# A change to a kernel

A Trainium2 kernel in raw Bass for eight cores. Each change is traced through the code before it is run; then its result is given, and at the end why.

## The inputs

From the reference program:

~~~python
D_MODEL = 1024
BATCH = 8
SEQ = 2048
DEPTH = 2
DEC_BATCH = 128
DEC_SEQ = 8
PAST_LEN = 16384
PAGE_SIZE = 128
H_A = 4
DV_A = D_MODEL // 2 // H_A
DK_A = DV_A // 2
GLA_LOWRANK = 16
GLA_TAU = 16.0
H_B = 4
DV_B = D_MODEL // 2 // H_B
DK_B = 128
H_C = 4
DK_C = D_MODEL // H_C
DV_C = 2 * DK_C
D_FF = ((8 * D_MODEL // 3 + 127) // 128) * 128
CHUNK = 64
ROPE_BASE = 10000.0
EPS = 1e-6
N_EVEN = (DEPTH + 1) // 2
N_ODD = DEPTH // 2
EVEN_SPLITS = (H_A * DK_A, H_A * DK_A, H_A * DV_A, H_A * DV_A, GLA_LOWRANK, H_B * DK_B, H_B * DK_B, H_B * DV_B, H_B * DV_B)
EVEN_IN = sum(EVEN_SPLITS)
ODD_SPLITS = (H_C * DK_C, H_C * DK_C, H_C * DV_C, H_C * DV_C)
ODD_IN = sum(ODD_SPLITS)
kernel_name = 'hybrid_gla_hgrn2_retnet_macaron_decode_step'
def setup_inputs(seed: int = 0) -> dict:
    key = jax.random.key(seed)
    ks = jax.random.split(key, 20)
    def nrm(k, shape, scale):
        return jax.random.normal(k, shape, jnp.float32) * scale
    return {
        'x_prompt': nrm(ks[0], (BATCH, SEQ, D_MODEL), 1.0),
        'x_sample': nrm(ks[1], (DEC_BATCH, DEC_SEQ, D_MODEL), 1.0),
        'state_gla': nrm(ks[2], (N_EVEN, DEC_BATCH, H_A, DK_A, DV_A), 0.5),
        'state_hgrn': nrm(ks[3], (N_EVEN, DEC_BATCH, H_B, DK_B, DV_B), 0.5),
        'state_ret': nrm(ks[4], (N_ODD, DEC_BATCH, H_C, DK_C, DV_C), 0.5),
        'norm_w': 1.0 + nrm(ks[5], (DEPTH, 6, D_MODEL), 0.05),
        'ffn_w_gate': nrm(ks[6], (DEPTH, 2, D_MODEL, D_FF), D_MODEL ** -0.5),
        'ffn_w_up': nrm(ks[7], (DEPTH, 2, D_MODEL, D_FF), D_MODEL ** -0.5),
        'ffn_w_down': nrm(ks[8], (DEPTH, 2, D_FF, D_MODEL), D_FF ** -0.5),
        'even_w_in': nrm(ks[9], (N_EVEN, D_MODEL, EVEN_IN), D_MODEL ** -0.5),
        'gla_w_gate2': nrm(ks[10], (N_EVEN, GLA_LOWRANK, H_A * DK_A), GLA_LOWRANK ** -0.5),
        'gla_b_gate': nrm(ks[11], (N_EVEN, H_A * DK_A), 0.1),
        'gla_norm_w': 1.0 + nrm(ks[12], (N_EVEN, DV_A), 0.05),
        'hgrn_lb_table': nrm(ks[13], (DEPTH + 1, H_B * DK_B), 0.5),
        'hgrn_norm_w': 1.0 + nrm(ks[14], (N_EVEN, DV_B), 0.05),
        'even_w_out': nrm(ks[15], (N_EVEN, H_A * DV_A + H_B * DV_B, D_MODEL), (H_A * DV_A + H_B * DV_B) ** -0.5),
        'odd_w_in': nrm(ks[16], (N_ODD, D_MODEL, ODD_IN), D_MODEL ** -0.5),
        'ret_norm_w': 1.0 + nrm(ks[17], (N_ODD, DV_C), 0.05),
        'odd_w_out': nrm(ks[18], (N_ODD, H_C * DV_C, D_MODEL), (H_C * DV_C) ** -0.5),
    }
~~~

## The kernel

This version passes the check below. Parts that the changes do not touch are left out, as marked.

~~~python
import numpy as np
import concourse.bass as bass
import concourse.mybir as mybir
from concourse.bass_utils import run_bass_kernel_spmd
F32, BF16 = mybir.dt.float32, mybir.dt.bfloat16
AF = mybir.ActivationFunctionType
ALU = mybir.AluOpType
D = 1024
NTOK = 2176
DFF = 2816
PAST = 16384
EPS = 1e-6
NCORE = 8
GAMMA = [1.0 - 2.0 ** (-5.0 - h) for h in range(4)]
BLOCKS = [[[0, 1, 16], [2, 3, 4]], [[5, 6, 7], [8, 9, 10]], [[11, 12, 13], [14, 15]]]
NB = 384
SAMPLE = 16
NWS = 10
NWD = 8
NE = 6
LAG = 7
NS0 = 3
def block_of(g, t):
    return 0 if t in BLOCKS[g][0] else 1
def cols_of(g, t):
    i = BLOCKS[g][block_of(g, t)].index(t)
    return slice(i * 128, (i + 1) * 128)
def width(g, b):
    return 128 * len(BLOCKS[g][b])
def late_width(g, b):
    return width(g, b) + 128 * (((g, b) == (2, 1)) - ((g, b) == (0, 0)))
def width_at(g, b, l, late):
    return late_width(g, b) if l and late else width(g, b)
def attn_tiles(g, b):
    return sorted(BLOCKS[g][b], key=lambda t: (t != SAMPLE, t))
def tiles_of(g):
    return BLOCKS[g][0] + BLOCKS[g][1]
def norm_before(g, l, i):
    if i > 0:
        return (g, l, i - 1)
    return (g, 0, 5) if l else None
def summed(g, l, i):
    return i in (1, 5)
def weave(mains, steps):
    steps = list(steps)
    for m in mains:
        yield m
        if steps:
            yield from steps.pop(0)
    for s in steps:
        yield from s
MAINS = ("er", "ev", "eqb", "eq", "ek", "eg", "ox", "og", "ov")
def make_order():
    order = []
    add = order.append
    def squares(g, l, i, b, kc):
        return ("sq", g, l, i, b, kc)
    def apply(g, l, i, b, kcs):
        return [("ap", g, l, i, b, kc) for kc in kcs]
    def pre_norm(g, l, i, b):
        return [[("st", g, l, i, b)], apply(g, l, i, b, range(4)), apply(g, l, i, b, range(4, 8))]
    def norms(g, l, i, b):
        steps = [[("st", g, l, i, b)]]
        if (l, i) == (1, 5):
            steps += [apply(g, l, i, b, range(4)), apply(g, l, i, b, range(4, 8)) + [("yout", g, b)]]
            if g < 2:
                steps += [[("xin", g + 1, b)], [squares(g + 1, 0, 0, b, kc) for kc in range(8)]] + pre_norm(g + 1, 0, 0, b)
            return steps
        nxt = (g, 1, 0) if i == 5 else (g, l, i + 1)
        for k0 in range(0, 8, 2):
            steps.append([x for kc in (k0, k0 + 1) for x in (("ap", g, l, i, b, kc), squares(*nxt, b, kc))])
        return steps + pre_norm(*nxt, b)
    def ffn(g, l, f, steps, lag=LAG):
        def gu(j, b):
            return ("gu", g, l, f, j, b)
        def dn(m, b):
            units = [("dn", g, l, f, m, b), squares(g, l, 4 * f + 1, b, m)]
            return units + [("xpre", g + 1, b)] if (l, f, m) == (1, 1, 7) and g < 2 else units
        order.extend(weave([gu(j, 0) for j in range(lag)], steps))
        for j in range(lag, 22):
            order.extend([gu(j, 0), gu(j - lag, 1)])
        for m in range(8):
            order.extend(dn(m, 0))
            if m < lag:
                add(gu(22 - lag + m, 1))
        chain = norms(g, l, 4 * f + 1, 0)
        for m in range(8):
            order.extend(dn(m, 1))
            if chain:
                order.extend(chain.pop(0))
        for c in chain:
            order.extend(c)
        return norms(g, l, 4 * f + 1, 1)
    def outproj(g, l, steps=()):
        order.extend(x for y in weave([[("op", g, l, m, 0), squares(g, l, 3, 0, m)] for m in range(8)], [[s] for s in steps]) for x in y)
        chain = norms(g, l, 3, 0)
        for m in range(8):
            order.extend([("op", g, l, m, 1), squares(g, l, 3, 1, m)])
            if chain:
                order.extend(chain.pop(0))
        for c in chain:
            order.extend(c)
        return norms(g, l, 3, 1)
    def gla_proj(g, b):
        tiles = BLOCKS[g][b]
        values = [[("ev", g, 0, t)] for t in tiles]
        values[-2].append(("eg", g, 0, 0, b))
        values[-1].append(("eg", g, 0, 1, b))
        gates = [[("er", g, h, b)] for h in range(4)]
        gates[0].append(("et", g, 0, 0, b))
        gates[1].append(("et", g, 0, 1, b))
        return [[("elr", g, b)]] + values + gates + [[(k, g, c, b)] for c in range(2) for k in ("eq", "ek")]
    def hgrn_proj(g, b):
        mains = [[("eg", g, 1, c, b)] for c in range(4)] + [[("ev", g, 1, t)] for t in BLOCKS[g][b]]
        mains += [[("eqb", g, c, b)] for c in range(4)] + [[("er", g, h, b)] for h in range(4, 8)]
        for c in range(4):
            mains[c + 1].append(("ef", g, c, b))
            mains[c + 2].append(("et", g, 1, c, b))
            mains[c + 3].append(("ey", g, c, b))
            mains[max(c + 4, len(mains) - 6 + c)].append(("em", g, c, b))
        return mains
    def even_attn(g, mx, b):
        steps = []
        tiles = attn_tiles(g, b)
        for n, t in enumerate(tiles):
            steps.append([("ea", g, mx, t)])
            steps.append([("eb", g, mx, t)] + ([("ez", g, mx, t)] if t < SAMPLE else []))
            if n and tiles[n - 1] < SAMPLE:
                steps[-2].append(("ec", g, mx, tiles[n - 1]))
        steps.append([("ec", g, mx, tiles[-1])])
        if g == 2 and b == 1:
            steps[-1].append(("estore", g, mx))
        return steps
    def with_states(g, l, seq):
# ... lines 135 to 138 left out
        for j in range(16):
            units += [[("os", g, p, j, 0)] + ([("on", g, p, j + 1)] if j < 15 else []), [("os", g, p, j, 1)]]
        mains = sum(1 for u in seq if u[0] in MAINS) - 3
        out, n, done = [], 0, 0
# ... lines 143 to 170 left out
    def even(g, steps):
        before, seq = steps, []
        for b in range(2):
            for mx, proj in enumerate((gla_proj, hgrn_proj)):
                seq.extend(x for y in weave(proj(g, b), [[c] for c in before]) for x in y)
                before = even_attn(g, mx, b)
        order.extend(with_states(g, 0, seq) if g else with_even_states(seq))
        return before
    def odd_proj(g, h, b):
        mains = ([[("ox", g, h, w, v, b)] for w in range(2) for v in range(2)]
                 + [[("ov", g, h, t)] for t in BLOCKS[g][b]] + [[("og", g, h, d, b)] for d in range(4)])
        mains[2].insert(0, ("orot", g, h, 0, b))
        mains[5].insert(0, ("orot", g, h, 1, b))
        return mains
# ... lines 185 to 203 left out
        before, seq = steps, []
# ... lines 205 to 218 left out
    order.extend(squares(0, 0, 0, 0, kc) for kc in range(8))
# ... lines 220 to 259 left out
def wd_of(u):
    return ("dn",) + u[1:5] if u[0] == "dn" else None
class Plan:
    RINGS = {"A": (0, 1), "B": (2, 3), "C": (4, 5), "F": (0, 1, 2)}
    @staticmethod
    def rings(u):
        if u[0] == "gu":
            return "AB"
        if u[0] == "dn":
            return "C"
        if u[0] in ("er", "elr", "eg", "eqb", "eq", "ek", "ev", "og", "ox", "ov", "op"):
            return "F"
        return ""
    def __init__(self):
        self.order = make_order()
        self.ws, self.ws_end = [], {}
        self.ws_place, self.bank = {}, {}
        turn = {r: 0 for r in self.RINGS}
        for u in self.order:
            for c in ws_of(u):
                if c not in self.ws_place:
# ... lines 281 to 287 left out
class Sig:
    def __init__(self, nc, name, known, step):
        self.sem, self.known, self.step, self.n, self.at = nc.alloc_semaphore(name), known, step, 0, {}
    def tick(self, key):
        self.n += self.step
        self.at[key] = self.n
        return self.sem, self.step
    def value(self, key):
        return self.known[key] if self.known is not None else self.step
class Eng:
    def __init__(self, e):
        self.e, self.seen = e, {}
    def wait_ge(self, sig, key):
        v = sig.value(key)
        if self.seen.get(sig, 0) < v:
            self.seen[sig] = v
            self.e.wait_ge(sig.sem, v)
def _consts():
# ... lines 306 to 308 left out
    pos = np.concatenate([np.arange(2048), np.tile(PAST + np.arange(8), 16)]).astype(np.float32)
# ... lines 310 to 341 left out
CONST_SHAPES = dict(ident=[128, 128], ones=[128, 128], rope=[128, 2, NTOK], mask0=[128, 2, 128],
                    scanm=[128, 2, NB], epsr=[3, 4, 2, 128], dmt=[128, 4, 2, 128], dkc=[128, 4, 2], bm=[128, 16],
                    hm=[128, 2])
IN_SHAPES = dict(
# ... lines 346 to 350 left out
OUT_SHAPES = dict(yT=[D, NTOK], gla_p=[4, 64, 128], hgrn_p=[4, 128, 128], ret_p=[4, 256, 512],
                  gla_s=[16, 4, 64, 128], hgrn_s=[16, 4, 128, 128], ret_s=[16, 4, 256, 512])
def build(known=None):
    nc = bass.Bass("TRN2", target_bir_lowering=False)
    P = Plan()
    dr = {}
    for k, shp in IN_SHAPES.items():
        dr[k] = nc.dram_tensor(k, shp, F32, kind="ExternalInput").ap()
    for k, shp in CONST_SHAPES.items():
        dr[k] = nc.dram_tensor("c_" + k, shp, F32, kind="ExternalInput").ap()
    for k, shp in OUT_SHAPES.items():
        dr[k] = nc.dram_tensor(k, shp, F32, kind="ExternalOutput").ap()
    scr_ret = nc.dram_tensor("scr_ret", [4, 256, 512], F32, kind="Internal").ap()
    pk_x = nc.dram_tensor("pk_x", [128, 8, 128], F32, kind="Internal").ap()
    pk_q = nc.dram_tensor("pk_q", [4, 128, 2, 128], BF16, kind="Internal").ap()
    pk_v = nc.dram_tensor("pk_v", [4, 128, 512], BF16, kind="Internal").ap()
    pk_k = nc.dram_tensor("pk_k", [4, 128, 256], BF16, kind="Internal").ap()
    pk_g = nc.dram_tensor("pk_g", [4, 128, 4, 128], BF16, kind="Internal").ap()
    pk_o = nc.dram_tensor("pk_o", [4, 128, 512], F32, kind="Internal").ap()
    pk_h = nc.dram_tensor("pk_h", [2, 128, 4, 128], BF16, kind="Internal").ap()
    def sb(name, shape, dt):
        return nc.alloc_sbuf_tensor(name, shape, dt)
    X = [sb("X%d" % b, [128, 8, NB], F32) for b in range(2)]
    XN = [sb("XN%d" % b, [128, 8, NB], BF16) for b in range(2)]
    HB = [sb("HB%d" % b, [128, 22, NB], BF16) for b in range(2)]
    YB = [sb("YB%d" % b, [128, 8, NB], F32) for b in range(2)]
    flat = [y[:, :, :].rearrange("p a n -> p (a n)") for y in YB]
    FB, FG, TQ = ([flat[0][:, i * NB:(i + 1) * NB] for i in r] for r in ((0, 1), (2, 3), (4, 5, 6, 7)))
    FG.append(flat[1][:, 1024:1024 + NB])
    XH = [x[:, 0:16, :].rearrange("p a n -> p (a n)").bitcast(F32).rearrange("p (a n) -> p a n", a=8) for x in HB]
    ZE = [flat[1][:, i * 512:(i + 1) * 512] for i in range(2)]
    WDR = sb("WDR", [128, NWD * 22 * 128], BF16)
    WD = [WDR[:, i * 2816:(i + 1) * 2816].rearrange("p (a n) -> p a n", a=22) for i in range(NWD)]
    QE = [WDR[:, i * 1536:(i + 1) * 1536].rearrange("p (a n) -> p a n", a=4) for i in (0, 1)]
    KE = [WDR[:, i * 1536:(i + 1) * 1536].rearrange("p (a n) -> p a n", a=4) for i in (2, 3)]
    VE = [WDR[:, i * 1536:(i + 1) * 1536].rearrange("p (a n) -> p a n", a=3) for i in (4, 5)]
    KT = [WDR[:, i * 1536:(i + 1) * 1536].rearrange("p (a n) -> p a n", a=3) for i in (6, 7)]
    SE = WDR[:, 13824:14848].bitcast(F32).rearrange("p (a n) -> p a n", a=4)
    TK = [WDR[:, 12288 + i * 768:12288 + (i + 1) * 768].bitcast(F32) for i in range(2)]
    SSQ = WDR[:, 15360:15616].rearrange("p (a n) -> p a n", a=2)
    SSV, SSK = WDR[:, 15616:16128], WDR[:, 16128:16384]
    S0F = [WDR[:, 16384 + i * 2048:18432 + i * 2048].bitcast(F32).rearrange("p (a n) -> p a n", a=2) for i in range(NS0)]
    E0F = [S0F[i // 2][:, i % 2, :] for i in range(NE)]
    ROPE = [WDR[:, b * 1536:(b + 1) * 1536].bitcast(F32).rearrange("p (a n) -> p a n", a=2) for b in range(2)]
    QK = [WDR[:, 3072 + b * 1536:4608 + b * 1536].rearrange("p (a n) -> p a n", a=4) for b in range(2)]
    VR = [WDR[:, 6144 + b * 1536:7680 + b * 1536].rearrange("p (a n) -> p a n", a=3) for b in range(2)]
    SR = [WDR[:, 9216 + i * 2048:11264 + i * 2048].bitcast(F32).rearrange("p (a n) -> p a n", a=2) for i in range(2)]
    SRB = [WDR[:, 13312 + i * 1024:14336 + i * 1024].rearrange("p (a n) -> p a n", a=2) for i in range(2)]
    QKF = flat[0][:, 0:4 * NB].rearrange("p (a n) -> p a n", a=4)
    QKC = flat[0][:, 4 * NB:6 * NB].rearrange("p (a n) -> p a n", a=2)
    QKS = flat[0][:, 6 * NB:8 * NB].rearrange("p (a n) -> p a n", a=2)
    ZR = [flat[1][:, b * 4 * NB:(b + 1) * 4 * NB].rearrange("p (a n) -> p a n", a=4) for b in range(2)]
    spare = [x[:, 16:22, :].rearrange("p a n -> p (a n)") for x in HB]
    SQ, VX = spare[0][:, 0:512], [spare[0][:, 512 + 512 * i:1024 + 512 * i] for i in range(2)]
    KX = [spare[0][:, 512 + 256 * i:768 + 256 * i] for i in range(2)]
    GS = spare[0][:, 1024:1536].rearrange("p (a n) -> p a n", a=4)
    KR = spare[0][:, 1536:2304].rearrange("p (a n) -> p a n", a=3)
    S0B = [spare[1][:, 1024 * i:1024 * i + 1024].rearrange("p (a n) -> p a n", a=2) for i in range(2)]
    LR = [spare[0][0:16, 1536 + NB * b:1536 + NB * (b + 1)] for b in range(2)]
    RS = [sb("RS%d" % b, [128, NB], F32) for b in range(2)]
    TMP = [sb("TMP%d" % i, [128, NB], F32) for i in range(2)]
    SGR = sb("SGR", [128, 2 * NB], F32)
    SGT = [SGR[:, i * NB:(i + 1) * NB] for i in range(2)]
    OS = SGR[:, 0:512]
    PT = [sb("PT%d" % i, [128, 512], BF16) for i in range(2)]
    RTN = sb("RTN", [128, 1024], F32)
    RT = [RTN[:, 0:512], RTN[:, 512:1024]]
    ACC = [RTN[:, b * NB:(b + 1) * NB] for b in range(2)]
    SQF = [[x[:, 1 + 2 * i:3 + 2 * i, :].rearrange("p a n -> p (a n)").bitcast(F32) for i in range(2)] for x in XN]
    RTR = [RTN[:, b * NB:(b + 1) * NB] for b in range(2)]
    BC = [sb("BC%d" % i, [128, 3, 4], F32) for i in range(2)]
    EL = [sb("EL%d" % i, [128, 4, 16], F32) for i in range(2)]
    NOML = sb("NOML", [128, 4], F32)
    RTS = sb("RTS", [128, 128], F32)
    ST = [sb("SA", [128, 2, 128], F32), sb("SB", [128, 4, 128], F32)]
    STB = [[sb("SAb%d" % i, [128, 2, 128], BF16) for i in range(2)], [sb("SBb%d" % i, [128, 4, 128], BF16) for i in range(2)]]
    WSR = sb("WSR", [128, 2 * NWS, 8, 128], BF16)
    WS = [WSR[:, 2 * i:2 * i + 2, :, :] for i in range(NWS)]
    IDENT = sb("IDENT", [128, 128], BF16)
    ONES = sb("ONES", [128, 128], BF16)
    MASK0 = sb("MASK0", [128, 2, 128], F32)
    SCANM = sb("SCANM", [128, 2, NB], BF16)
    EPSR = sb("EPSR", [3, 4, 2, 128], BF16)
    DMT = [SGR[:, 512:768].rearrange("p (a n) -> p a n", a=2), sb("DMT1", [128, 2, 128], F32)]
    DKC = sb("DKC", [128, 4, 2], F32)
    BM = sb("BM", [128, 16], F32)
    HM = sb("HM", [128, 2], F32)
    NW = sb("NW", [128, 96], F32)
    NWH = sb("NWH", [128, 96], F32)
    W2 = sb("W2", [16, 256], BF16)
    NBG = sb("NBG", [128, 2], F32)
    GLANW = sb("GLANW", [128, 1], F32)
    HGNW = sb("HGNW", [128, 1], F32)
    RETNW = sb("RETNW", [128, 4], F32)
    LBT = sb("LBT", [128, 3, 4], F32)
    LB = sb("LB", [128, 4], F32)
    OML = sb("OML", [128, 4], F32)
    EX = [[sb("EX%d%d" % (i, b), [128, 4, 3, 4], F32) for b in range(2)] for i in range(2)]
    PS = [nc.alloc_psum_tensor("PS%d" % i, [128, 512], F32) for i in range(7)]
    PSN = 6
    PS7 = nc.alloc_psum_tensor("PS7", [128, 512], F32)
    PST, PSS = PS7[:, 0:256].bitcast(BF16), PS7[:, 256:512]
    sigs = {}
    def sig(name, step=1):
        sigs[name] = Sig(nc, name, known.get(name) if known else None, step)
        return sigs[name]
# ... lines 457 to 462 left out
    d_wd = [sig("d_wd%d" % i, 16) for i in range(NWD)]
    d_rope = [sig("d_rope%d" % b, 16) for b in range(2)]
    d_dq = [sig("d_dq%d" % i, 16) for i in range(2)]
    d_s0 = [sig("d_s0%d" % i, 16) for i in range(NS0)]
    d_e0 = [sig("d_e0%d" % i, 16) for i in range(NE)]
    d_e0o = [sig("d_e0o%d" % i, 16) for i in range(NE)]
    d_s0o = [sig("d_s0o%d" % i, 16) for i in range(NS0)]
    d_srld = [sig("d_srld%d" % i, 16) for i in range(2)]
    d_srst = [sig("d_srst%d" % i, 16) for i in range(2)]
    d_stout = sig("d_stout", 16)
# ... lines 473 to 487 left out
    def nwi(l, i, kc):
        return (l * 6 + i) * 8 + kc
    def qk_ready(g, mx, b):
        return (prd, ("ek", g, 1, b)) if mx == 0 else (emd, ("em", g, 3, b))
    def prompt_tiles(g, b):
        return sum(1 for t in BLOCKS[g][b] if t < SAMPLE)
    def block_done(E, g, mx, b):
        if b or g:
            g2, b2 = (g, 0) if b else (g - 1, 1)
            E.wait_ge(outm, ("eb", g2, mx, attn_tiles(g2, b2)[-1]))
            if SAMPLE in BLOCKS[g2][b2]:
                E.wait_ge(s0k, ("es", g2, mx, 15))
    def state_src(mx, j):
        if mx == 0:
            return dr["sgla"][j].rearrange("(c u) d v -> (u d) c v", u=2)
        return dr["shg"][j].rearrange("h d v -> d h v")
    def earlier_tile(g, t, n):
        tiles = [x for x in tiles_of(g) if x < SAMPLE]
        i = tiles.index(t) - n
        return tiles[i] if i >= 0 else None
    def last_tile(g, b):
        return BLOCKS[g][b][-1]
    def last_ret(g, b):
        return [t for t in BLOCKS[g][b] if t < SAMPLE][-1]
    def last_prompt(g):
        return [t for t in tiles_of(g) if t < SAMPLE][-1]
    def tensor_program(engine):
        E = Eng(engine)
        mm = engine.matmul
        emptied = {}
        def take(bank, by, key):
            if bank in emptied:
                E.wait_ge(*emptied[bank])
            emptied[bank] = (by, key)
            return PS[bank] if bank < 7 else PS7
        def weights_here(u):
            slots = []
            for c in ws_of(u):
                s = P.ws_place[c]
                E.wait_ge(d_ws[s], c)
                slots.append(WS[s])
            return slots
        def normed(g, l, i, b):
            E.wait_ge(apl, ("ap", g, l, i, b, 7))
        E.wait_ge(d_constp, "w2")
        E.wait_ge(c_dve, "masks")
        for u in P.order:
            k, g = u[0], u[1]
            if k == "st":
# ... lines 537 to 563 left out
            elif k == "dn":
# ... lines 565 to 568 left out
                for j in range(22):
                    E.wait_ge(hid, ("gu", g, l, f, j, b))
                    ins = mm(py[:, 0:n], WD[m][:, j, :], HB[b][:, j, 0:n], start=j == 0, stop=j == 21)
                ins.then_inc(*dnm.tick(u))
            elif k == "op":
# ... lines 574 to 577 left out
                for kc in range(nkc):
# ... lines 579 to 581 left out
                    elif l and kc % 4 == 0:
                        E.wait_ge(ogr, ("od", g, kc // 4, b))
                        if g == 2 and b == 1:
                            E.wait_ge(*((d_hs, kc // 4) if kc < 8 else (ogr, ("sf", g, kc // 4, 1))))
                    ins = mm(py[:, 0:n], w[:, kc // 8 if l else m % 2, kc % 8, :], HB[b][:, kc, 0:n], start=kc == 0, stop=kc == nkc - 1)
                ins.then_inc(*dnm.tick(u))
            elif k in ("er", "elr", "eqb", "eq", "ek", "og", "ox") or (k == "eg" and u[2] == 1):
# ... lines 589 to 605 left out
            elif k in ("ev", "ov"):
# ... lines 607 to 609 left out
                weights_here(u)
                s0, s1 = (P.ws_place[c] for c in ws_of(u))
                ps = take(P.bank[u, "F"], pra, u)
                for kc in range(8):
# ... lines 614 to 751 left out
    def scalar_program(engine):
        E = Eng(engine)
        act = engine.activation
        for u in P.order:
# ... lines 756 to 816 left out
            elif k == "er":
                _, g, h, b = u
                n = width(g, b)
                E.wait_ge(prm, u)
                act(out=HB[b][:, h, 0:n], in_=PS[P.bank[u, "F"]][:, 0:n], func=AF.Silu).then_inc(*pra.tick(u))
            elif k == "elr":
                b = u[2]
# ... lines 824 to 890 left out
            elif k == "en":
                _, g, mx, j = u
                n = 256 if mx == 0 else 512
                E.wait_ge(d_e0[j % NE], u)
                if j >= 2:
                    E.wait_ge(s0m, ("es", g, mx, j - 2))
                act(out=S0B[j % 2][:, 0, 0:n], in_=E0F[j % NE][:, 0:n], func=AF.Copy).then_inc(*s0c.tick(u))
            elif k == "ob" and u[3] == SAMPLE:
                _, g, h, t = u
# ... lines 900 to 903 left out
            elif k == "sf" and u[3] == 0:
                _, g, p, i = u
                E.wait_ge(osd, ("os", g, p, 15, 0))
                if out_before.get(u):
                    E.wait_ge(osm, out_before[u])
# ... lines 909 to 938 left out
            elif k == "ec":
                R = RT[ec_place[u]]
# ... lines 941 to 946 left out
            elif k == "og":
                _, g, h, d, b = u
                n = width(g, b)
                E.wait_ge(prm, u)
                act(out=HB[b][:, h * 4 + d, 0:n], in_=PS[P.bank[u, "F"]][:, 0:n], func=AF.Silu).then_inc(*pra.tick(u))
            elif k == "ox":
                _, g, h, w, v, b = u
# ... lines 954 to 975 left out
                act(out=SRB[srb_place[u]][:, :, :], in_=SR[h % 2][:, :, :], func=AF.Copy).then_inc(*srb.tick(u))
            elif k == "on":
                _, g, p, j = u
                s = j % NS0
                E.wait_ge(d_s0[s], ("os", g, p, j, 0))
                before = ("os", g, p, j - 2, 0) if j >= 2 else None
                if before:
                    E.wait_ge(s0m, before)
                act(out=S0B[j % 2][:, :, :], in_=S0F[s][:, :, :], func=AF.Copy).then_inc(*s0c.tick(u))
    def vector_program(engine):
        E = Eng(engine)
        tt, ts, stt, copy = engine.tensor_tensor, engine.tensor_scalar, engine.scalar_tensor_tensor, engine.tensor_copy
        def mul(out, a, b2):
            return tt(out=out, in0=a, in1=b2, op=ALU.mult)
        def plus(out, a, b2):
            return tt(out=out, in0=a, in1=b2, op=ALU.add)
# ... lines 992 to 1012 left out
        for u in P.order:
            k, g = u[0], u[1]
            if k == "ap":
# ... lines 1016 to 1023 left out
                else:
                    w = NW if i == 3 else NWH
                    T = TMP[tmp % 2]
# ... lines 1027 to 1031 left out
            elif k == "gu":
# ... lines 1033 to 1037 left out
                    E.wait_ge(d_pg, 3)
                if u == ("gu", 0, 1, 1, 0, 0):
                    E.wait_ge(d_pk, 3)
                if u[:1] + u[3:] == ("gu", 1, 0, 0) and g == 1:
                    E.wait_ge(d_ph, l)
                mul(HB[b][:, j, 0:n], SGT[P.bank[u, "A"]][:, 0:n], PS[P.bank[u, "B"]][:, 0:n]).then_inc(*hid.tick(u))
                if u == ("gu", 0, 0, 0, 2, 1):
                    bounds()
# ... lines 1046 to 1140 left out
            elif k == "ez":
# ... lines 1142 to 1149 left out
                z = ZE[ez_place[u]].rearrange("p (a n) -> p a n", a=4)
                stt(out=z, in0=src, scalar=w[:, 0:1], in1=HB[b][:, mx * 4:mx * 4 + 4, cs], op0=ALU.mult, op1=ALU.mult).then_inc(*ozd.tick(u))
            elif k == "en":
                _, g, mx, j = u
# ... lines 1154 to 1158 left out
            elif k == "es":
# ... lines 1160 to 1168 left out
                for h in range(4):
                    c, pr = (h // 2, slice(h % 2 * 64, h % 2 * 64 + 64)) if mx == 0 else (h, slice(0, 128))
                    src = ps[pr, c * 256 + h % 2 * 128:c * 256 + h % 2 * 128 + 128] if mx == 0 else ps[:, h * 128:(h + 1) * 128]
                    v = slice(c * 128, (c + 1) * 128)
                    ins = stt(out=E0F[j % NE][pr, v], in0=src, scalar=EL[mx][pr, c, j:j + 1], in1=E0F[j % NE][pr, v], op0=ALU.mult, op1=ALU.add)
                ins.then_inc(*s0u.tick(u))
            elif k == "orot":
# ... lines 1176 to 1203 left out
            elif k == "oq":
# ... lines 1205 to 1211 left out
                for d in range(4):
                    ins = stt(out=ZR[b][:, d, cs], in0=src[:, d * 128:(d + 1) * 128], scalar=RETNW[:, d:d + 1], in1=HB[b][:, h * 4 + d, cs], op0=ALU.mult, op1=ALU.mult)
                ins.then_inc(*ozd.tick(u))
            elif k == "ob" and u[3] < SAMPLE:
# ... lines 1216 to 1231 left out
            elif k == "on":
                _, g, p, j = u
                E.wait_ge(d_ss, p)
                if j >= 2:
                    E.wait_ge(s0k, ("os", g, p, j - 2, 1))
                ts(out=KX[j % 2][:, :], in0=SSK[:, :], scalar1=BM[:, j:j + 1], scalar2=None, op0=ALU.mult).then_inc(*s0v.tick(u))
            elif k == "os":
                _, g, p, j, v = u
                s = j % NS0
                if v == 0:
                    E.wait_ge(s0m, u)
                    o = OS[:, :].rearrange("p (d n) -> p d n", d=4)[:, :, j * 8:j * 8 + 8]
                    plus(o, o, PSS[:, 0:32].rearrange("p (d n) -> p d n", d=4)).then_inc(*osd.tick(u))
                E.wait_ge(s0c, ("on", g, p, j))
                E.wait_ge(s0k, u)
                stt(out=S0F[s][:, v, :], in0=S0F[s][:, v, :], scalar=float(GAMMA[p] ** 8), in1=PS[4 + v * (p % 2)][:, :], op0=ALU.mult, op1=ALU.add).then_inc(*s0u.tick(u))
            elif k == "sf" and u[3] == 0:
                _, g, p, i = u
# ... lines 1250 to 1254 left out
    def gpsimd_program(engine):
        E = Eng(engine)
# ... lines 1257 to 1262 left out
        def load(n):
            c, s = P.ws[n], n % NWS
            if c[0] == "gu":
                _, g, l, f, j = c
                dma(out=WS[s][:, :, :, :], in_=dr["wgu"][l, f, j]).then_inc(*d_ws[s].tick(c))
            elif c[0] == "elr":
                dma(out=WS[s][:, 0, :, 0:16], in_=dr["elr"]).then_inc(*d_ws[s].tick(c))
            elif c[0] == "oo":
                dma(out=WS[s][:, :, :, :], in_=dr["owout"][c[2]].rearrange("p (a k) n -> p a k n", a=2)).then_inc(*d_ws[s].tick(c))
            else:
                w, c0 = ("ewin", c[2]) if c[0] == "e" else ("owin", c[2]) if c[0] == "o" else ("ewout", 2 * c[2])
                dma(out=WS[s][:, :, :, :], in_=dr[w][c0:c0 + 2].rearrange("a p k n -> p a k n")).then_inc(*d_ws[s].tick(c))
# ... lines 1275 to 1285 left out
        for u in P.order:
# ... lines 1287 to 1319 left out
            if u[0] == "en":
# ... lines 1321 to 1323 left out
                E.wait_ge(tbl, ("et", g, mx, nch - 1, 0))
                st = E0F[j % NE][:, 0:nch * 128].rearrange("p (c v) -> p c v", c=nch)
                engine.tensor_tensor(out=st, in0=st, in1=EL[mx][:, 0:nch, j:j + 1].broadcast_to([128, nch, 128]), op=ALU.mult).then_inc(*s0e.tick(u))
            if u[0] == "ec":
# ... lines 1328 to 1331 left out
                r, z = (x.rearrange("p (a n) -> p a n", a=4) for x in (RT[ec_place[u]], ZE[ez_place[("ez",) + u[1:]]]))
                engine.tensor_tensor(out=HB[b][:, mx * 4:mx * 4 + 4, cs], in0=z, in1=r, op=ALU.mult).then_inc(*ogt.tick(u))
            if u[0] == "od":
                _, g, h, b = u
# ... lines 1336 to 1338 left out
                for d in range(4):
                    ins = engine.tensor_tensor(out=HB[b][:, 4 * h + d, 0:n], in0=ZR[b][:, d, 0:n], in1=RTR[b][:, 0:n], op=ALU.mult)
                ins.then_inc(*ogr.tick(u))
            if u[0] == "sf" and u[3] == 1:
                _, g, p, i = u
                E.wait_ge(ors, u)
                E.wait_ge(ozd, ("sf", g, p, 0))
                for d in range(4):
                    out = GS[:, d, :] if g == 1 else HB[1][:, 4 * p + d, 256:384]
                    ins = engine.tensor_tensor(out=out, in0=OS[:, d * 128:(d + 1) * 128], in1=RTS[:, :], op=ALU.mult)
                ins.then_inc(*ogr.tick(u))
            first = u[:4] == ("gu", 0, 0, 0)
            entry = 4 if u[0] == "gu" and u[2:4] == (0, 0) else 0
            if u[0] == "gu" and u[5] == 0 and (0 <= u[4] - entry < NWD if not first else u[4] >= 6 and u[4] % 2 == 0):
                _, g, l, f, m, b = u
                m = m // 2 - 3 if first else m - entry
                if f:
# ... lines 1356 to 1360 left out
                        for h in (2, 3) if g < 2 else (3,):
                            E.wait_ge(d_srst[h % 2] if g < 2 else d_stout, (g, h, 1))
                    if g or l == 0:
                        out, n = (d_s0o, NS0) if g else (d_e0o, NE)
                        for s in range(n):
                            j = max(j for j in range(16) if j % n == s)
                            E.wait_ge(out[s], ("os", g, 2 * g - 2 + l, j, 1) if g else ("es", g, 1, j))
                    else:
                        E.wait_ge(d_pq, 3)
# ... lines 1370 to 1374 left out
    def sync_program(engine):
        E = Eng(engine)
# ... lines 1377 to 1380 left out
        def constants():
            for name, dst in (("mask0", MASK0), ("dkc", DKC), ("bm", BM), ("hm", HM), ("bg", NBG),
                              ("glanw", GLANW), ("hgnw", HGNW), ("retnw", RETNW), ("lbt", LBT)):
                dma(out=dst[tuple(slice(None) for _ in dst.shape)], in_=dr[name]).then_inc(*d_const.tick(name))
        def load_state(u):
            k, g, h, j = u[:4]
            s = j % NS0
            if k == "en":
                e = j % NE
                if h or j >= NE:
                    E.wait_ge(d_e0o[e], ("es", g, h, j - NE) if j >= NE else ("es", g, 0, max(i for i in range(16) if i % NE == e)))
                E.wait_ge(dnm, ("dn", g, 0, 0, 7, 1))
                n, nc2 = (256, 2) if h == 0 else (512, 4)
                dma(out=E0F[e][:, 0:n].rearrange("p (c v) -> p c v", c=nc2), in_=state_src(h, j)).then_inc(*d_e0[e].tick(u))
            else:
                before = s0_before.get(u)
                if before:
                    E.wait_ge(d_s0o[s], before)
                E.wait_ge(dnm, ("dn", g, h % 2, 0, 7, 1))
                dma(out=S0F[s][:, :, :], in_=dr["sret"][j, h].rearrange("(c p) v -> p c v", p=128)).then_inc(*d_s0[s].tick(u))
        def spans(g, b):
            n, c0 = 128 * prompt_tiles(g, b), BLOCKS[g][b][0] * 128
            yield slice(0, n), slice(c0, c0 + n)
            if last_tile(g, b) == SAMPLE:
                yield slice(n, n + 128), slice(2048, 2176)
        for u in P.order:
# ... lines 1407 to 1434 left out
            elif k == "orope":
                if g == 2:
                    E.wait_ge(d_ph, 1)
                    for p in range(2):
                        dma(out=HB[1][:, 4 * p:4 * p + 4, 256:384], in_=pk_h[p]).then_inc(*d_hs.tick(p))
                for b in range(2):
                    E.wait_ge(dnm, ("dn", g, 1, 0, 7, 1))
# ... lines 1442 to 1446 left out
            elif k == "park":
# ... lines 1448 to 1455 left out
                E.wait_ge(pra, ("og", g, h, 3, 0))
                dma(out=pk_g[h], in_=HB[0][:, 4 * h:4 * h + 4, 256:384]).then_inc(*d_pg.tick(h))
                E.wait_ge(scp, ("oa", g, h, SAMPLE))
                dma(out=pk_k[h], in_=KR[:, 2, :]).then_inc(*d_pk.tick(h))
                E.wait_ge(pra, ("ob", g, h, SAMPLE))
                dma(out=pk_o[h], in_=OS[:, :]).then_inc(*d_po.tick(h))
            elif k == "sload":
# ... lines 1463 to 1469 left out
                    E.wait_ge(ogr, ("sf", (p + 1) // 2, p - 1, 1))
                for dst, src in ((SSQ, pk_q[p]), (SSV, pk_v[p]), (SSK, pk_k[p]), (GS, pk_g[p]), (OS[:, :], pk_o[p])):
                    dma(out=dst, in_=src).then_inc(*d_ss.tick(p))
                for j in range(2):
                    load_state(("os", g, p, j, 0))
            elif k == "sf" and g == 1 and u[3] == 1:
                E.wait_ge(ogr, u)
# ... lines 1477 to 1502 left out
            elif k == "eload":
                for j in range(NE):
                    load_state(("en", 0, u[2], j))
            elif k == "es":
                _, g, h, j = u
                n, nc2, dst = (256, 2, dr["gla_s"][j].rearrange("(c u) d v -> (u d) c v", u=2)) if h == 0 else (512, 4, dr["hgrn_s"][j].rearrange("h d v -> d h v"))
                E.wait_ge(s0u, u)
                dma(out=dst, in_=E0F[j % NE][:, 0:n].rearrange("p (c v) -> p c v", c=nc2)).then_inc(*d_e0o[j % NE].tick(u))
                if 2 <= j < 18 - NE:
                    load_state(("en", g, h, j + NE - 2))
            elif k == "os":
                _, g, h, j, v = u
                s = j % NS0
                if v == 0:
                    if j + 2 < 16:
                        load_state(("os", g, h, j + 2, 0))
                else:
                    E.wait_ge(s0u, u)
                    dma(out=dr["ret_s"][j, h].rearrange("(c p) v -> p c v", p=128), in_=S0F[s][:, :, :]).then_inc(*d_s0o[s].tick(u))
            elif k == "estore":
                E.wait_ge(std, ("eb", g, u[2], last_prompt(g)))
# ... lines 1524 to 1526 left out
                    dma(out=dr["hgrn_p"].rearrange("h d v -> d h v"), in_=ST[1][:, :, :]).then_inc(*d_stout.tick("hgrn"))
        for b in range(2):
            E.wait_ge(d_y[b], (2, b))
        for s in range(NS0):
            E.wait_ge(d_s0o[s], [x for x in P.order if x[0] == "os" and x[3] % NS0 == s][-1])
        E.wait_ge(d_stout, (2, 3, 1))
    sgt_before, pt_before, out_before, bc_before, state_before, s0_before, rot_before, kr_before, ec_before = {}, {}, {}, {}, {}, {}, {}, {}, {}
    eg_before, ef_before, et_before, tq_before, tk_before, k1_before, se_before, ez_before = {}, {}, {}, {}, {}, {}, {}, {}
    ez_place, ec_place, acc_before = {}, {}, {}
    srb_place, srb_read, srb_before, copies = {}, {}, {}, []
    seen = {}
    def follow(table, ring, u, key):
        if ring in seen:
            table[u] = seen[ring]
        seen[ring] = key
    for u in P.order:
        if u[0] == "sq" and u[5] == 1 and summed(*u[1:4]):
            follow(acc_before, ("acc", u[4]), u, u[:5] + (5,))
        if u[0] == "gu":
            follow(sgt_before, ("sgt", P.bank[u, "A"]), u, u)
        elif u[0] in ("ea", "oa"):
            follow(pt_before, ("pt", u[3] % 2), u, ("eb" if u[0] == "ea" else "ob",) + u[1:])
            if u[0] == "oa":
                i = BLOCKS[u[1]][block_of(u[1], u[3])].index(u[3])
                follow(kr_before, ("kr", i), u, (outm, ("ob",) + u[1:]) if u[3] < SAMPLE else (d_pk, u[2]))
        elif u[0] in ("ez", "oq") or (u[0] == "sf" and u[3] == 0):
            follow(out_before, "out", u, u[:3] + (1,) if u[0] == "sf" else ({"ez": "ec", "oq": "oc"}[u[0]],) + u[1:])
            if u[0] == "ez":
                ez_place[u] = len(ez_place) % 2
                follow(ez_before, ("ez", ez_place[u]), u, ("ec",) + u[1:])
        elif u[0] == "ec":
            ec_place[u] = len(ec_place) % 2
            follow(ec_before, ("ec", ec_place[u]), u, u)
        elif u[0] == "eg":
            follow(eg_before, ("eg", u[3] % 3), u, u)
        elif u[0] == "ef":
            follow(k1_before, ("k1", u[2] % 2), u, u)
            follow(tq_before, ("tq", u[2]), u, None)
            if seen.get(("fb", u[2] % 2)):
                ef_before[u] = seen["fb", u[2] % 2]
        elif u[0] == "et":
            mx, c = u[2], u[3]
            if mx == 0:
                follow(tq_before, ("tq", c), u, None)
                follow(et_before, ("fb", c % 2), u, u)
            else:
                seen["fb", c % 2] = u
            follow(tk_before, ("tk", c % 2), u, (prd, ("ek", u[1], c, u[4])) if mx == 0 else (ekd, ("ey", u[1], c, u[4])))
            seen["tq", c] = (prd, ("eq", u[1], c, u[4])) if mx == 0 else (emd, ("em", u[1], c, u[4]))
        if u[0] == "olc" or (u[0] == "oy" and u[3] < last_prompt(u[1])):
# ... lines 1577 to 1581 left out
        elif u[0] == "eb" and u[3] < SAMPLE:
            follow(state_before, ("state", u[2]), u, u)
            if u[3] > 0:
                follow(se_before, "se", u, u)
        elif u[0] == "orot":
            follow(rot_before, "rot", u, u)
        elif u[0] == "os" and u[4] == 0:
            follow(s0_before, ("s0", u[3] % NS0), u, u[:4] + (1,))
    for c in copies:
        srb_read[("ob", c[1], c[2], tiles_of(c[1])[0] if c[0] == "olc" else c[3] + 1)] = srb_place[c]
    with nc.Block() as block:
        @block.tensor
        def _(e):
            tensor_program(e)
        @block.scalar
        def _(e):
            scalar_program(e)
        @block.vector
        def _(e):
            vector_program(e)
        @block.gpsimd
        def _(e):
            gpsimd_program(e)
        @block.sync
        def _(e):
            sync_program(e)
    return nc, {n: s.at for n, s in sigs.items()}
_NC_CACHE = {}
def _get_nc():
    if 0 not in _NC_CACHE:
        _, known = build()
        _NC_CACHE[0], _ = build(known)
    return _NC_CACHE[0]
# ... lines 1615 to 1666 left out
def kernel(**inputs):
    nc = _get_nc()
    maps = make_in_maps(**inputs)
    res = run_bass_kernel_spmd(nc, maps, core_ids=list(range(NCORE)))
    return assemble(res.results)
~~~

## The check

Each version is built for the chip and then run in the instruction-level simulator with its race detector on. The run must end, and the outputs must be finite and agree with the reference within bounds. A version can fail by a data race, a semaphore race, a deadlock, NaN or inf, wrong values, a read of memory that it has not written, or a refusal by the build. The simulator fills memory that was never written with NaN and refuses most reads of bytes that still belong to an earlier tile.

## Change 1, to the kernel above

~~~diff
--- before.py
+++ after.py
@@ -19,7 +19,9 @@
 NWD = 8
 NE = 6
 LAG = 7
-NS0 = 3
+NS0 = (5, 3)
+def place_of(p, j):
+    return j % NS0[p % 2]
 def block_of(g, t):
     return 0 if t in BLOCKS[g][0] else 1
 def cols_of(g, t):
@@ -389,7 +391,7 @@
     TK = [WDR[:, 12288 + i * 768:12288 + (i + 1) * 768].bitcast(F32) for i in range(2)]
     SSQ = WDR[:, 15360:15616].rearrange("p (a n) -> p a n", a=2)
     SSV, SSK = WDR[:, 15616:16128], WDR[:, 16128:16384]
-    S0F = [WDR[:, 16384 + i * 2048:18432 + i * 2048].bitcast(F32).rearrange("p (a n) -> p a n", a=2) for i in range(NS0)]
+    S0F = [WDR[:, 16384 + i * 2048:18432 + i * 2048].bitcast(F32).rearrange("p (a n) -> p a n", a=2) for i in range(3)]
     E0F = [S0F[i // 2][:, i % 2, :] for i in range(NE)]
     ROPE = [WDR[:, b * 1536:(b + 1) * 1536].bitcast(F32).rearrange("p (a n) -> p a n", a=2) for b in range(2)]
     QK = [WDR[:, 3072 + b * 1536:4608 + b * 1536].rearrange("p (a n) -> p a n", a=4) for b in range(2)]
@@ -400,6 +402,7 @@
     QKC = flat[0][:, 4 * NB:6 * NB].rearrange("p (a n) -> p a n", a=2)
     QKS = flat[0][:, 6 * NB:8 * NB].rearrange("p (a n) -> p a n", a=2)
     ZR = [flat[1][:, b * 4 * NB:(b + 1) * 4 * NB].rearrange("p (a n) -> p a n", a=4) for b in range(2)]
+    S0F += [x[:, 8:14, :].rearrange("p a n -> p (a n)")[:, 0:2048].bitcast(F32).rearrange("p (a n) -> p a n", a=2) for x in HB]
     spare = [x[:, 16:22, :].rearrange("p a n -> p (a n)") for x in HB]
     SQ, VX = spare[0][:, 0:512], [spare[0][:, 512 + 512 * i:1024 + 512 * i] for i in range(2)]
     KX = [spare[0][:, 512 + 256 * i:768 + 256 * i] for i in range(2)]
@@ -463,10 +466,10 @@
     d_wd = [sig("d_wd%d" % i, 16) for i in range(NWD)]
     d_rope = [sig("d_rope%d" % b, 16) for b in range(2)]
     d_dq = [sig("d_dq%d" % i, 16) for i in range(2)]
-    d_s0 = [sig("d_s0%d" % i, 16) for i in range(NS0)]
+    d_s0 = [sig("d_s0%d" % i, 16) for i in range(5)]
     d_e0 = [sig("d_e0%d" % i, 16) for i in range(NE)]
     d_e0o = [sig("d_e0o%d" % i, 16) for i in range(NE)]
-    d_s0o = [sig("d_s0o%d" % i, 16) for i in range(NS0)]
+    d_s0o = [sig("d_s0o%d" % i, 16) for i in range(5)]
     d_srld = [sig("d_srld%d" % i, 16) for i in range(2)]
     d_srst = [sig("d_srst%d" % i, 16) for i in range(2)]
     d_stout = sig("d_stout", 16)
@@ -976,7 +979,7 @@
                 act(out=SRB[srb_place[u]][:, :, :], in_=SR[h % 2][:, :, :], func=AF.Copy).then_inc(*srb.tick(u))
             elif k == "on":
                 _, g, p, j = u
-                s = j % NS0
+                s = place_of(p, j)
                 E.wait_ge(d_s0[s], ("os", g, p, j, 0))
                 before = ("os", g, p, j - 2, 0) if j >= 2 else None
                 if before:
@@ -1038,6 +1041,8 @@
                     E.wait_ge(d_pg, 3)
                 if u == ("gu", 0, 1, 1, 0, 0):
                     E.wait_ge(d_pk, 3)
+                if g and (l, f, j) == (0, 1, 8):
+                    E.wait_ge(d_s0o[3 + b], ("os", g, 2 * g - 2, 13 + b, 1))
                 if u[:1] + u[3:] == ("gu", 1, 0, 0) and g == 1:
                     E.wait_ge(d_ph, l)
                 mul(HB[b][:, j, 0:n], SGT[P.bank[u, "A"]][:, 0:n], PS[P.bank[u, "B"]][:, 0:n]).then_inc(*hid.tick(u))
@@ -1237,7 +1242,7 @@
                 ts(out=KX[j % 2][:, :], in0=SSK[:, :], scalar1=BM[:, j:j + 1], scalar2=None, op0=ALU.mult).then_inc(*s0v.tick(u))
             elif k == "os":
                 _, g, p, j, v = u
-                s = j % NS0
+                s = place_of(p, j)
                 if v == 0:
                     E.wait_ge(s0m, u)
                     o = OS[:, :].rearrange("p (d n) -> p d n", d=4)[:, :, j * 8:j * 8 + 8]
@@ -1343,6 +1348,8 @@
                 _, g, p, i = u
                 E.wait_ge(ors, u)
                 E.wait_ge(ozd, ("sf", g, p, 0))
+                if p == 2:
+                    E.wait_ge(d_s0o[4], ("os", g, p, 14, 1))
                 for d in range(4):
                     out = GS[:, d, :] if g == 1 else HB[1][:, 4 * p + d, 256:384]
                     ins = engine.tensor_tensor(out=out, in0=OS[:, d * 128:(d + 1) * 128], in1=RTS[:, :], op=ALU.mult)
@@ -1361,7 +1368,7 @@
                         for h in (2, 3) if g < 2 else (3,):
                             E.wait_ge(d_srst[h % 2] if g < 2 else d_stout, (g, h, 1))
                     if g or l == 0:
-                        out, n = (d_s0o, NS0) if g else (d_e0o, NE)
+                        out, n = (d_s0o, NS0[l]) if g else (d_e0o, NE)
                         for s in range(n):
                             j = max(j for j in range(16) if j % n == s)
                             E.wait_ge(out[s], ("os", g, 2 * g - 2 + l, j, 1) if g else ("es", g, 1, j))
@@ -1384,7 +1391,7 @@
                 dma(out=dst[tuple(slice(None) for _ in dst.shape)], in_=dr[name]).then_inc(*d_const.tick(name))
         def load_state(u):
             k, g, h, j = u[:4]
-            s = j % NS0
+            s = place_of(h, j)
             if k == "en":
                 e = j % NE
                 if h or j >= NE:
@@ -1470,7 +1477,7 @@
                     E.wait_ge(ogr, ("sf", (p + 1) // 2, p - 1, 1))
                 for dst, src in ((SSQ, pk_q[p]), (SSV, pk_v[p]), (SSK, pk_k[p]), (GS, pk_g[p]), (OS[:, :], pk_o[p])):
                     dma(out=dst, in_=src).then_inc(*d_ss.tick(p))
-                for j in range(2):
+                for j in range(2 if p % 2 else 3):
                     load_state(("os", g, p, j, 0))
             elif k == "sf" and g == 1 and u[3] == 1:
                 E.wait_ge(ogr, u)
@@ -1512,10 +1519,10 @@
                     load_state(("en", g, h, j + NE - 2))
             elif k == "os":
                 _, g, h, j, v = u
-                s = j % NS0
+                s, ahead = place_of(h, j), 2 if h % 2 else 3
                 if v == 0:
-                    if j + 2 < 16:
-                        load_state(("os", g, h, j + 2, 0))
+                    if j + ahead < 16:
+                        load_state(("os", g, h, j + ahead, 0))
                 else:
                     E.wait_ge(s0u, u)
                     dma(out=dr["ret_s"][j, h].rearrange("(c p) v -> p c v", p=128), in_=S0F[s][:, :, :]).then_inc(*d_s0o[s].tick(u))
@@ -1527,8 +1534,8 @@
                     dma(out=dr["hgrn_p"].rearrange("h d v -> d h v"), in_=ST[1][:, :, :]).then_inc(*d_stout.tick("hgrn"))
         for b in range(2):
             E.wait_ge(d_y[b], (2, b))
-        for s in range(NS0):
-            E.wait_ge(d_s0o[s], [x for x in P.order if x[0] == "os" and x[3] % NS0 == s][-1])
+        for s in range(5):
+            E.wait_ge(d_s0o[s], [x for x in P.order if x[0] == "os" and place_of(x[2], x[3]) == s][-1])
         E.wait_ge(d_stout, (2, 3, 1))
     sgt_before, pt_before, out_before, bc_before, state_before, s0_before, rot_before, kr_before, ec_before = {}, {}, {}, {}, {}, {}, {}, {}, {}
     eg_before, ef_before, et_before, tq_before, tk_before, k1_before, se_before, ez_before = {}, {}, {}, {}, {}, {}, {}, {}
@@ -1586,7 +1593,7 @@
         elif u[0] == "orot":
             follow(rot_before, "rot", u, u)
         elif u[0] == "os" and u[4] == 0:
-            follow(s0_before, ("s0", u[3] % NS0), u, u[:4] + (1,))
+            follow(s0_before, ("s0", place_of(u[2], u[3])), u, u[:4] + (1,))
     for c in copies:
         srb_read[("ob", c[1], c[2], tiles_of(c[1])[0] if c[0] == "olc" else c[3] + 1)] = srb_place[c]
     with nc.Block() as block:
~~~

### Trace

1. Hunks in order.
 - `NS0 = (5, 3)` and `place_of(p, j)`: slot rule, five slots for even p, three for odd p.
 - `S0F` keeps three slots in `WDR`. `S0F +=` adds slots 3 and 4, rows 8:14 of `HB[0]` and `HB[1]`.
 - `d_s0` and `d_s0o` grow to five semaphores each.
 - ScalarE `on` and VectorE `os` take the new slot.
 - VectorE `gu` with (l, f, j) = (0, 1, 8) and g > 0 waits on `d_s0o[3 + b]`.
 - GpSimd `sf` with p == 2 waits on `d_s0o[4]`.
 - The `WD` guard on GpSimd uses `NS0[l]`.
 - `load_state`, the `sload` loop, the `os` prefetch on SP, the final waits and `s0_before` follow the new rule.

2. Shape of the new slots. `x[:, 8:14, :]` flattens to 6*384 = 2304 bf16. The first 2048 become 1024 fp32, viewed as 2 x 512, which matches the other slots. The bytes start at 8*384*2 = 6144 within the row, a multiple of 4. They cover row 8 up to one third of row 13. `E0F` was built earlier from indices 0..2 only, so it is unchanged. No SBUF is added.

3. Which phase uses slots 3 and 4? The guard names p as `2 * g - 2 + l`, so p = 0 (g=1) and p = 2 (g=2) belong to layer 0, while p = 1, 3 belong to layer 1 and use slots 0..2. In layer 0, the printed writers of `HB` in the mixer are `er` at `HB[b][:, h, ...]`, h 0..7, and `ec` at `mx * 4:mx * 4 + 4`, rows 0..7. `spare` is rows 16:22. Rows 8..13 are clear of these. The ScalarE and VectorE code of `eqb`, `em` and others is left out and is not guessed at. Layer 1 writes rows 0..15 through `og`, when only slots 0..2 are live.

4. Does the first load into slot 3 run over hidden activations still being read? At `os` j=0, v=0 SP calls `load_state` for j=3, slot 3. It waits `dnm` for `("dn", g, 0, 0, 7, 1)`, because h % 2 = 0. That matmul group is the last of the FFN and reads `HB[1]`; the m=7, b=0 group precedes it on TensorE. Matmuls complete in program order according to the Trainium skill's TensorE page, so both `HB` buffers have been read. The `hid` waits inside `dn` put VectorE's writes before it too.

5. Leftovers of `XH` (rows 0:16) in columns 256:384 of `HB[1]` for g=2, where width is 256 and `gu` does not overwrite them: the xpre load feeds the norms which feed `gu` and then that `dn`. The load comes behind the whole chain. The wait lines behind the xpre load are left out.

6. Prefetch by hand, p=0. `sload` loads j = 0, 1, 2 into slots 0, 1, 2. `os` j=0 loads 3, j=1 loads 4. `os` j=2 loads 5 into slot 0; `s0_before` gives `("os",1,0,0,1)`, whose store SP issued two units earlier. Middle, j=7: load 10, slot 0, after store 5. Last, j=12: load 15, slot 0, after store 10; j=13 gives 16 and stops. Every load is issued exactly once. The wait always names a store already issued by SP, so SP cannot block on itself.

7. The early load of j=2 into slot 2, `WDR` 20480:22528, inside `WD[7]` (19712:22528). It has the same `dnm` wait on m=7, the last reader of `WD[7]`. The other mixer views in `WDR` end at 16384. This closes.

8. Change of period. For p=0 the last uses are slot 0: j=15, slot 1: 11, slot 2: 12, slot 3: 13, slot 4: 14. p=1, j=0 waits for store 15, j=1 for 11, j=2 for 12. p=2, j=3 waits for `("os",1,0,13,1)`. `follow` uses `place_of`, so tables and slots agree. For p=1, j loads j+2 after store j-1, as before.

9. Are data arrival and reuse ordered on the compute side? ScalarE waits `d_s0[s]` under `("os", g, p, j, 0)`, the key that `load_state` ticks. VectorE waits `s0c` before writing `S0F[s]`. SP waits `s0u` before the store. The next load in the slot waits for the store. One slot has one load and one store outstanding, each with its own semaphore, so no later increment can fill an earlier count.

10. Handing rows 8..13 back to the FFN. `gu` j < 8 writes rows 0..7. At j=8, b=0 VectorE waits `d_s0o[3]` for j=13; at b=1 it waits `d_s0o[4]` for j=14. `gu` j = 9..13 follow on the same engine. Stores 13 and 14 are the last in these slots, and each implies that its load, ScalarE read and VectorE update are done. Both keys exist for p = 2g-2. The multiply sits after the wait.

11. A writer before the FFN: `sf` for g=2 writes `HB[1][:, 4 * p + d, 256:384]`; p=2 gives rows 8..11, inside slot 4. The added GpSimd wait for `("os", 2, 2, 14, 1)` precedes those tensor_tensor writes. Could SP wait back on this `sf`? SP issues store 14 at its `os` unit, before `sf`, so no cycle. p=3 writes rows 12..15, after slot 4 is retired. For g=1 the target is `GS` in row 16 and beyond, outside the slot.

12. Does that parked result survive? Slot 4 has no later load after j=14 of p=2. Layer 0's `gu` in g=2, b=1 is 256 columns wide by `width_at` with l=0. The rows are intact for `op`.

13. The `WD` guard: f=1, l=0 gives n=5 and waits j = 15, 11, 12, 13, 14; l=1 gives n=3 and waits 15, 13, 14. With j % 3 these are slots 0, 1, 2. Both match `place_of`. In group 0 the `E0F` branch is untouched; there `s = place_of(h, j)` is computed but unused.

14. Final waits: for s = 0..2 the last `os` are in p=3, for s = 3, 4 in p=2, j = 13, 14. The last entry has v=1, the key ticked by the store. The earlier waits on `d_s0o[3]` and `[4]` in group 1 precede group 2's stores through the FFN and `dnm` chain, so their counts are not overtaken.

15. No fault follows from the printed lines. The riskiest access is the parked write of `sf` p=2 into slot 4's bytes, closed by `E.wait_ge(d_s0o[4], ("os", g, p, 14, 1))`. The remaining doubt is an unprinted even-layer use of `HB` rows 8..13. The forecast is a pass.

Verdict before the run: it passes the check (chance of passing: 86 in 100).

### Result

The version passed the check. It also gave the right result on a Trainium2 chip.

## Why change 1 passed

A near version failed with a data race:

~~~text
RaceCondition: Single-core race (core 0)
WRITE(HB1) without proper synchronization with prior op READ(HB1) that updates d_s0o4 to 96, but this WRITE only waited on d_s0o4 >= 80. The prior op is SDMA packets on HWDGE queue of SP (qSPDynamicHW) engines 0,1,2,3,4,5,6,7,8,9,10,11,12,13,14,15 (#289 on engine 0).
Prior Instruction I-39541 :  SP DMACopy out=[dt.float32@ret_s_set+7602176:[[512, 128], [65536, 2], [1, 512]]] in=[dt.float32@HB1_set+1536:[[4224, 128], [512, 2], [1, 512]]] queue=qSPDynamicHW mode=Copy oob_is_err=True cce_op=AluOpType.bypass single_packet=False ant_dge_precooked=True  update:S[d_s0o4]+=16
[cut]
~~~

From that version to this one:

~~~diff
--- before.py
+++ after.py
@@ -1349,4 +1349,6 @@
                 E.wait_ge(ors, u)
                 E.wait_ge(ozd, ("sf", g, p, 0))
+                if p == 2:
+                    E.wait_ge(d_s0o[4], ("os", g, p, 14, 1))
                 for d in range(4):
                     out = GS[:, d, :] if g == 1 else HB[1][:, 4 * p + d, 256:384]
~~~

The change adds slots 3 and 4 in rows 8 to 13 of `HB`. The tightest spot is the end of p = 2 in group 2. There the GpSimd `sf` branch writes `HB[1][:, 4 * p + d, 256:384]`, rows 8 to 11, inside slot 4, while the store of j = 14 may still be reading that slot. The line that orders them is `E.wait_ge(d_s0o[4], ("os", g, p, 14, 1))`.

The near version lacks only this wait. Its message fits exactly. Offset 1536 in fp32 is row 8 (8 × 384 / 2). Offset 7602176 in `ret_s` is 14 × 524288 + 2 × 131072, so j = 14, h = 2. Slot 4 stores j = 4, 9, 14 for p = 0 (counts 16, 32, 48) and again for p = 2 (64, 80, 96). The writer had only 80 behind it, the store of j = 9, likely inherited through the load of j = 14. The message does not print the writing instruction; the `sf` multiply is the likely one, since the added wait removes the race. The rule comes from the code and the message: a compute write must be ordered behind the completion of a DMA that still reads the bytes, here by a wait on its completion count.

The trace in hindsight. The forecast was right, and step 11 decided it: it placed rows 8..11 in slot 4 and named the wait that the near version lacks.

Step 6 has one false detail: "whose store SP issued two units earlier". The `os` units run (0,1), (1,0), (1,1), (2,0), so the store is three `os` units earlier; the order still holds.

Step 12 says "The rows are intact for `op`" from layer 0's width alone. Layer 1's first FFN also runs before that `op`, and its width depends on a `late` argument in left-out lines, so that conclusion was unsupported there; the pass settles it. Step 3's list of the printed `HB` writers in the mixer is incomplete: it names `er` and `ec` but omits the `sf` branch, which in layer 0 of group 2 (p = 2) writes rows 8 to 11 of `HB[1]`. Step 11 supplies that writer. Steps 3 and 5 also rested on left-out lines, `HB` writers and the waits behind the xpre load, and the pass settles those for the simulator.

To carry over. When DMA slots are placed in part of a buffer that other phases write, list every later writer of those rows, including small writes of parked results on other engines. For each, check that it is ordered behind the completion of the final store in that slot, since the previous store's count is not enough.
